# A change to a kernel

A Trainium2 kernel in raw Bass. Each change is traced through the code before it is run; then its result is given, and at the end why.

## The inputs

From the reference program:

~~~python
D_MODEL = 1024
BATCH = 1
SEQ = 512
DEPTH = 2
DEC_BATCH = 8
DEC_SEQ = 8
PAST_LEN = 512
PAGE_SIZE = 128
N_MIXERS = 2
N_FOX_LAYERS = (DEPTH + 1) // 2
N_MLSTM_LAYERS = DEPTH // 2
FOX_HEADS = 16
FOX_HEAD_DIM = D_MODEL // FOX_HEADS
FOX_Q_BLOCK = 128
FOX_IN = 3 * D_MODEL + FOX_HEADS
MLSTM_HEADS = 8
MLSTM_DV = D_MODEL // MLSTM_HEADS
MLSTM_DK = MLSTM_DV // 2
MLSTM_CHUNK = 64
MLSTM_IN = 2 * MLSTM_HEADS * MLSTM_DK + 2 * D_MODEL + 2 * MLSTM_HEADS
MOE_GROUPS = 4
MOE_EXPERTS_PER_GROUP = 8
MOE_EXPERTS = MOE_GROUPS * MOE_EXPERTS_PER_GROUP
MOE_TOP_K = 2
MOE_HIDDEN = 256
RMS_EPS = 1e-6
F32 = jnp.float32
kernel_name = 'hybrid_fox_mlstm_hmoe_step'
~~~

The reference program's inputs, by name, type and shape:

~~~text
x_prompt: float32 [1, 512, 1024]
x_sample: float32 [8, 8, 1024]
cache_k: float32 [1, 40, 128, 16, 64]
cache_v: float32 [1, 40, 128, 16, 64]
cache_logf: float32 [1, 40, 128, 16]
page_table: int32 [8, 4]
state_C: float32 [1, 8, 8, 64, 128]
state_n: float32 [1, 8, 8, 64]
state_m: float32 [1, 8, 8]
norm_mix: float32 [2, 1024]
norm_ffn: float32 [2, 1024]
norm_final: float32 [1024]
fox_w_in: float32 [1, 1024, 3088]
fox_b_f: float32 [1, 16]
fox_w_out: float32 [1, 1024, 1024]
mlstm_w_in: float32 [1, 1024, 3088]
mlstm_b_i: float32 [1, 8]
mlstm_b_f: float32 [1, 8]
mlstm_head_norm: float32 [1, 8, 128]
mlstm_w_out: float32 [1, 1024, 1024]
moe_w_group: float32 [2, 1024, 4]
moe_b_group: float32 [2, 4]
moe_w_router: float32 [2, 1024, 32]
moe_b_router: float32 [2, 32]
moe_w_gate: float32 [2, 32, 1024, 256]
moe_w_up: float32 [2, 32, 1024, 256]
moe_w_down: float32 [2, 32, 256, 1024]
~~~

## The kernel

This version passes the check below. Parts that the changes do not touch are left out, as marked.

~~~python
from contextlib import ExitStack
import numpy as np
import concourse.bass as bass
from concourse import mybir
F32 = mybir.dt.float32
I32 = mybir.dt.int32
U32 = mybir.dt.uint32
ALU = mybir.AluOpType
ACT = mybir.ActivationFunctionType
AX = mybir.AxisListType.X
P = 128
D = 1024
KC = D // P
PROMPT, SB, SS = 512, 8, 8
SAMP = SB * SS
NT = PROMPT // P + 1
TOK = PROMPT + SAMP
ROWS = [P] * (NT - 1) + [SAMP]
FH, FD = 16, 64
PAIRS = FH // 2
PAGE, NPAGE = 128, 4
PAST = PAGE * NPAGE
MH, MK, MV = 8, 64, 128
MPAIRS = MH // 2
# ... lines 25 to 48 left out
FOX_AT, FOX_W = {}, 0
# ... lines 50 to 79 left out
    def __init__(self, eng, sem, base=0):
        self.eng, self.sem, self.base, self.n = eng, sem, base, 0
# ... lines 82 to 89 left out
def trunk(nc, i, o):
    with ExitStack() as ctx:
        def lasting(name):
            return ctx.enter_context(nc.semaphore(name))
# ... lines 94 to 96 left out
        def sem(name):
            while len(taken) <= len(phases):
                taken.append([])
            taken[len(phases)].append(name)
            return sets[len(phases) % 2][len(taken[len(phases)]) - 1]
        def sb(name, shape, dt=F32, where=ctx):
            return where.enter_context(nc.sbuf_tensor(name, shape, dt))
        ps = ctx.enter_context(nc.psum_tensor("ps", [P, 8, 512], F32))
        psf = ps[:].rearrange("p b n -> p (b n)")
        ps2 = ps[:].rearrange("p (c b) n -> p c (b n)", b=2)
        h_dram = [nc.dram_tensor(f"h_rows{n}", (TOK, D), F32, kind="Internal").ap() for n in range(2)]
        y_dram = nc.dram_tensor("expert_rows", (2 * TOK, D), F32, kind="Internal").ap()
        negc_dram = nc.dram_tensor("negc_rows", (FH, PROMPT), F32, kind="Internal").ap()
# ... lines 110 to 112 left out
        x = sb("x", [P, NT, D])
        rows = sb("rows", [P, NT, D])
# ... lines 115 to 124 left out
        ident = const("ident")
        passed = lasting("passed")
        def alone(eng):
            eng.sem_inc(passed, 1)
        filled = lasting("filled")
        def fill_rows(sp):
# ... lines 131 to 136 stand in the diff
                pe.matmul(ps[:, bank, :], ident, const("ones")[:, 0:512], start=True, stop=True)
        def log_sigmoid_act(act, neg_abs, e, u, lnu, bent, rounded, logged):
# ... lines 139 to 154 left out
        def fox():
            dx = ExitStack()
            pages = sb("pages", [1, SB * NPAGE], I32, where=dx)
            arena = sb("fox_arena", [P, FOX_W], where=dx)
            def part(name, w=None):
                at, full = FOX_AT[name]
                return arena[:, at:at + (w or full)]
            qT = part("qT").rearrange("p (c t) -> p c t", c=PAIRS)
            kT = part("kT").rearrange("p (c t) -> p c t", c=PAIRS)
# ... lines 164 to 172 stand in the diff
                         negc_dram[2 * p:2 * p + 2, 0:n].unsqueeze(0).broadcast_to([P, 2, n])).then_inc(landed, 16)
        def mask_rows(pool, tri, p, t, masked):
            own = tri[:, (p + 1) % 2, :, TRI[t] + t * P:TRI[t] + (t + 1) * P]
            pool.tensor_tensor(own, own, const("neg_causal").unsqueeze(1).broadcast_to([P, 2, P]), ALU.add).then_inc(masked, 1)
        def fox_project(pages, arena, qT, kT, v, tri):
# ... lines 178 to 181 left out
            negp = flat[0:FH, SB * (PAST + SS):SB * (PAST + SS) + PROMPT]
            knat = rows
            late = FOX_AT["kpg"][0]
            wblk = arena[:, late:late + 3 * KC * 512].rearrange("p (r c n) -> p r c n", r=3, c=KC)
            late += 3 * KC * 512
            z, neg_abs, e, u, lnu = (arena[0:FH, late + n * TOK:late + (n + 1) * TOK] for n in range(5))
            lf = lnu
            late += 5 * TOK
            lfs = arena[0:FH, late:late + 2 * (PAST + SS)].rearrange("p (u t) -> p u t", u=2)
            late += 2 * (PAST + SS)
            lf_nat = arena[:, late:late + NT * FH].rearrange("p (n h) -> p n h", h=FH)
            late += NT * FH
            lf_pages = arena[:, late:late + SB * NPAGE * FH].rearrange("p (n h) -> p n h", h=FH)
            late += SB * NPAGE * FH
            wf = arena[:, late:late + KC * FH].rearrange("p (c h) -> p c h", c=KC)
            late += KC * FH
            bf = arena[0:FH, late:late + 1]
            assert late < FOX_AT["tri"][0] + FOX_AT["tri"][1] // 2
# ... lines 200 to 203 left out
            w_in = [sem(f"fw_in{s}") for s in range(3)]
# ... lines 205 to 208 left out
            past_in, past_turned, past_kept = lasting("past_in"), sem("past_turned"), sem("past_kept")
# ... lines 210 to 215 left out
            def load_gain(eng, layer, k, landed):
                g = i["norm_ffn" if k else "norm_mix"]
                eng.dma_start(gains[:, 2 * layer + k, :], g[layer, :].rearrange("(p c) -> p c", c=KC)).then_inc(landed, 16)
            def load_block(sp, k):
                b = BLOCKS[k]
                sp.dma_start(wblk[:, k % 3], w_view[:, :, b * 512:b * 512 + 512]).then_inc(w_in[k % 3], 16)
            def sp_(sp):
                for n in range(L):
                    sp.dma_start(x[:, n, :], i["x_prompt"][0, n * P:(n + 1) * P, :]).then_inc(x_in[n], 16)
                sp.dma_start(x[0:SAMP, L, :], i["x_sample"].rearrange("b s d -> (b s) d")).then_inc(x_in[L], 16)
                sp.dma_start(wf, w_view[:, :, 3 * D:3 * D + FH]).then_inc(wf_in, 16)
# ... lines 227 to 276 left out
            def keys(pe, g):
                pe.wait_ge(w_in[g // 4], 16)
# ... lines 279 to 298 left out
            def pe_(pe):
# ... lines 300 to 314 left out
                for g in range(PAIRS):
# ... lines 316 to 321 left out
                    if g == 4:
                        pe.wait_ge(past_in, 16 * SB * NPAGE)
# ... lines 324 to 327 left out
                pe.wait_ge(k_kept, PAIRS)
                pe.wait_ge(past_kept, SB)
                for m in range(2 * L):
                    blk, n = divmod(m, L)
                    if n == 0:
                        pe.wait_ge(w_in[(2 + blk) % 3], 16 * (1 + blk))
# ... lines 334 to 349 left out
                for g in range(PAIRS):
                    pe.wait_ge(w_in[(4 + g // 4) % 3], 32)
# ... lines 352 to 361 left out
            def keep_values(eng, m):
                who = m % 2
                if m < 2 * L:
                    blk, n = divmod(m, L)
                    eng.wait_ge(v_done, m + 1)
                    dst, src = v[:, n, blk * 512:blk * 512 + 512], ps[:, m % 4, :]
                else:
                    blk = m - 2 * L
                    eng.wait_ge(v_done, 2 * L + 1)
                    dst, src = v[0:SAMP, L, blk * 512:blk * 512 + 512], ps[blk * SAMP:(blk + 1) * SAMP, blk, :]
                if who:
                    eng.tensor_copy(dst, src).then_inc(v_kept[1], 1)
                else:
                    eng.activation(dst, src, ACT.Copy).then_inc(v_kept[0], 1)
            def act_(act):
                act.dma_start(cst[:, 0:P], i["consts"][:, 0:P]).then_inc(ident_in, 16)
                load_gain(act, 0, 0, gain_in)
                act.dma_start(pages[:], i["page_table"].rearrange("(o b) n -> o (b n)", o=1)).then_inc(pages_in, 16)
# ... lines 380 to 395 left out
            def dve_(dve):
                dve.memset(sq[:], 1.0).then_inc(zeroed, 1)
                ch = Chain(dve, own)
                def mean(n):
                    dve.wait_ge(squared, n + 1)
                    dve.tensor_scalar(ms[:, n:n + 1], sq[:, n:n + 1], 1.0 / D, EPS, ALU.mult, ALU.add).then_inc(meaned, 1)
# ... lines 402 to 426 left out
                dve.tensor_tensor_scan(negp, const("ones", FH)[:, 0:PROMPT], lf[:, 0:PROMPT], 0.0,
# ... lines 428 to 431 left out
                for b in range(SB):
                    if b >= 2:
                        dve.wait_ge(negs_ready, b - 1)
                    ch.step(dve.tensor_copy(lfs[:, b % 2, PAST:], lf[:, PROMPT + b * SS:PROMPT + (b + 1) * SS]))
# ... lines 436 to 450 left out
                        keep_keys(n)
            phases.append(dict(sp=sp_, pool=pool_, pe=pe_, act=act_, dve=dve_))
# ... lines 453 to 459 stand in the diff
            tri = part("tri").rearrange("p (u h k) -> p u h k", u=2, h=2)
            spread = part("spread")
            sc = part("sc").rearrange("p (u k) -> p u k", u=6)
            flat = rows[:].rearrange("p n d -> p (n d)")
            pT = flat[:, 0:2 * QT_ * PROMPT].rearrange("p (h k q) -> p h k q", h=2, k=QT_)
            pa = ExitStack()
            negm = sb("pa_negmax", [P, 2 * STEPS], where=pa)
            rsum = sb("pa_sum", [P, 2 * STEPS], where=pa)
            rinv = sb("pa_inv", [P, 2 * STEPS], where=pa)
# ... lines 469 to 484 stand in the diff
            tri_in = [[sem(f"tri_in{u}_{t}") for t in range(QT_)] for u in range(2)]
            masked, s_done, m_done = sem("pa_masked"), sem("pa_s_done"), sem("pa_m_done")
            p_ready, t_done, t_kept = sem("pa_p_ready"), sem("pa_t_done"), [sem("pa_t_kept_a"), sem("pa_t_kept_v")]
# ... lines 488 to 494 stand in the diff
            dt_done, dt_kept, dts_kept, zero_d = sem("dt_done"), sem("dt_kept"), sem("dts_kept"), sem("d_zero")
            do_done, dinverted, do_kept, dot_done, dot_kept = (sem("do_done"), sem("d_inverted"), sem("do_kept"),
                                                               sem("dot_done"), sem("dot_kept"))
            PREP = 6
            def sp_(sp):
                def pair_rows(p):
                    for t in range(QT_):
                        if p >= 2:
                            sp.wait_ge(m_done, 2 * (QT_ * (p - 2) + t + 1))
                        tri_rows(sp, tri, p, t, tri_in[p % 2][t])
                def past_rows(b):
                    if b >= 2:
                        sp.wait_ge(dtopped, b - 1)
                    sp.dma_start(dbias[:, b % 2, 0:PAST], negs_dram[:, b, :].unsqueeze(1).broadcast_to([FH, SS, PAST])
                                 ).then_inc(db_in[b % 2], 16)
                pair_rows(1)
                sp.dma_start(negS, negs_new_dram.unsqueeze(1).broadcast_to([FH, SS, SB * SS])).then_inc(dec_in, 16)
                for p in range(2, PAIRS):
                    pair_rows(p)
                    if p - 2 < NPAGE:
# ... lines 515 to 530 stand in the diff
                        pool.wait_ge(tri_in[p % 2][t], 16 * ((p + 1) // 2))
                        mask_rows(pool, tri, p, t, masked)
                masks(1)
                for p in range(2, PAIRS):
                    masks(p)
                    if p - 2 < NPAGE:
                        load_page(pool, i["cache_v"], vpg[0], pages, 0, p - 2, v_in[0])
                pool.wait_ge(masked, QT_ * (PAIRS - 1))
                ch = Chain(pool, dec_own)
                ch(pool.memset(qbd, 0.0))
                for h in range(2):
                    r = slice(h * FD, (h + 1) * FD)
                    for j in range(2):
                        at = 16 * j + 8 * h
                        ch(pool.tensor_copy(qbd[r, :, j:PAIRS:2, at:at + SS].rearrange("d b g s -> d g b s"),
                                            qT[r, j:PAIRS:2, PROMPT:TOK].rearrange("d g (b s) -> d g b s", s=SS)))
# ... lines 547 to 552 stand in the diff
                    pool.tensor_tensor(dbias[:, b % 2, PAST:].rearrange("p (c s) -> p c s", s=SS),
                                       const("dec_mask")[:, b * SAMP:(b + 1) * SAMP].rearrange("p (c s) -> p c s", s=SS),
                                       negS[:, b * SS:(b + 1) * SS].unsqueeze(1).broadcast_to([P, SB, SS]), ALU.add
# ... lines 556 to 565 stand in the diff
                    pe.wait_ge(m_done, 2 * (s - 1))
                for h in range(2):
                    r = slice(h * FD, (h + 1) * FD)
                    mm = pe.matmul(ps[:, 2 * (s % 2) + h, 0:(t + 1) * P], qT[r, p, t * P:(t + 1) * P], kT[r, p, 0:(t + 1) * P],
                                   start=True, stop=True)
                mm.then_inc(s_done, 1)
            def turn_weights(pe, s):
                t = s % QT_
                for h in range(2):
# ... lines 575 to 577 left out
                    for k in range(t + 1):
                        mm = pe.transpose(ps[:, 4 + h, k * P:(k + 1) * P], sc[:, (2 * s + h) % 6, k * P:(k + 1) * P], ident)
                    mm.then_inc(t_done, 1)
            def values(pe, p):
                for h in range(2):
                    pe.wait_ge(t_kept[h], QT_ * (p + 1))
                if p:
                    pe.wait_ge(o_kept, p)
                for k in range(QT_):
                    for h in range(2):
                        mm = pe.matmul(ps[h * FD:(h + 1) * FD, 6, k * P:PROMPT], v[:, k, (2 * p + h) * FD:(2 * p + h + 1) * FD],
                                       pT[:, h, k, k * P:PROMPT], start=(k == 0), stop=(k == QT_ - 1))
                mm.then_inc(pv_done, 1)
                pe.wait_ge(inverted, p + 1)
                for t in range(QT_):
                    for h in range(2):
                        n = 2 * (QT_ * p + t) + h
                        mm = pe.matmul(ps[h * FD:(h + 1) * FD, 7, t * P:(t + 1) * P], rinv[:, n:n + 1].broadcast_to([P, FD]),
                                       ident, start=True, stop=True)
                mm.then_inc(rb_done, 1)
            def d_turn_keys(pe, b, pairs):
                for p in pairs:
                    n = PAIRS * b + p
# ... lines 601 to 607 stand in the diff
                if b:
                    pe.wait_ge(dot_kept, 2 * b)
                else:
                    pe.wait_ge(o_kept, PAIRS)
                for g in range(NPAGE):
                    pe.transpose(ps[:, 6, g * P:(g + 1) * P], pr[:, b % 2, g * P:(g + 1) * P], ident)
                pe.transpose(ps[0:SAMP, 7, 0:P], pr[:, b % 2, PAST:W], ident).then_inc(dt_done, 1)
# ... lines 615 to 626 stand in the diff
            def d_scores(pe, b):
                for u in range(2):
                    pe.wait_ge(kt_kept[u], 4 * b + 4)
                if b:
                    pe.wait_ge(dtopped, b)
                else:
                    pe.wait_ge(dec_own, PREP)
                    for h in range(2):
                        pe.wait_ge(t_kept[h], STEPS)
# ... lines 636 to 642 left out
            def d_turn_out(pe, b):
                pe.wait_ge(do_kept, b + 1)
                for t in range(2):
                    mm = pe.transpose(ps[:, 6, t * P:(1 + t) * P], d_o[:, t * P:(t + 1) * P], ident)
                mm.then_inc(dot_done, 1)
            def pe_(pe):
                scores(pe, 0)
# ... lines 650 to 663 stand in the diff
                    if b < SB:
                        d_turn_keys(pe, b, range(4, PAIRS))
# ... lines 666 to 671 left out
            def keep_turned(eng, s, h):
                p, t = divmod(s, QT_)
                eng.wait_ge(t_done, 2 * s + h + 1)
                if p and t == 0:
                    eng.wait_ge(pv_done, p)
                dst = pT[:, h, 0:t + 1, t * P:(t + 1) * P]
                src = ps[:, 4 + h, 0:(t + 1) * P].rearrange("p (k q) -> p k q", q=P)
                if h:
                    eng.tensor_copy(dst, src).then_inc(t_kept[1], 1)
                else:
                    eng.activation(dst, src, ACT.Copy).then_inc(t_kept[0], 1)
            def act_(act):
                def soft(s):
                    t = s % QT_
                    for h in range(2):
                        n = 2 * s + h
                        act.wait_ge(m_done, n + 1)
                        act.activation(sc[:, n % 6, 0:(t + 1) * P], sc[:, n % 6, 0:(t + 1) * P], ACT.Exp, bias=negm[:, n:n + 1],
                                       scale=-1.0, accum_out=rsum[:, n:n + 1]).then_inc(p_ready, 1)
                def keep_spread(p):
                    act.wait_ge(rb_done, p + 1)
                    if p:
                        act.wait_ge(o_kept, p)
                    act.activation(spread, ps[:, 7, :], ACT.Copy).then_inc(rb_kept, 1)
                for s in range(STEPS + 3):
                    if 2 <= s < STEPS + 2:
# ... lines 698 to 702 left out
                def d_keep_keys(b, p):
                    act.wait_ge(kt_done, PAIRS * b + p + 1)
                    if p == 0:
                        if b:
                            act.wait_ge(ds_done, b)
                        else:
                            act.wait_ge(pv_done, PAIRS)
                    act.activation(KT_[:, p, :], ps[:, p % 4, :], ACT.Copy).then_inc(kt_kept[0], 1)
                def d_soft(b):
                    act.wait_ge(dtopped, b + 1)
                    act.activation(pr[:, b % 2, :], pr[:, b % 2, :], ACT.Exp, bias=dnegtop[:, b:b + 1], scale=-1.0,
                                   accum_out=dtotal[:, b:b + 1]).then_inc(dp_ready, 1)
                def d_keep_weights(b):
                    act.wait_ge(dt_done, b + 1)
                    if b:
                        act.wait_ge(do_done, b)
# ... lines 719 to 732 left out
            def dve_(dve):
                def maximum(s):
# ... lines 735 to 738 left out
                    dve.wait_ge(s_done, s + 1)
                    for h in range(2):
# ... lines 741 to 743 left out
                        dve.tensor_tensor_reduce(sc[:, n % 6, 0:w], ps[:, 2 * (s % 2) + h, 0:w], tri[:, (p + 1) % 2, h, TRI[t]:TRI[t] + w],
                                                 -1.0, -NEG, ALU.add, ALU.min, negm[:, n:n + 1]).then_inc(m_done, 1)
# ... lines 746 to 749 left out
                def output(p):
                    dve.wait_ge(rb_kept, p + 1)
                    dve.tensor_tensor(turned[:, p, 0:PROMPT], ps[:, 6, :], spread, ALU.mult).then_inc(o_kept, 1)
                for s in range(STEPS + 3):
                    if 2 <= s < STEPS + 2:
# ... lines 755 to 757 left out
                    if s < STEPS:
# ... lines 759 to 761 left out
                dve.memset(prT[SAMP:P, NPAGE, :], 0.0).then_inc(zero_d, 1)
                dve.wait_ge(zero_d, 1)
                def d_keep_keys(b, p):
# ... lines 765 to 770 stand in the diff
                    dve.wait_ge(db_ready, b + 1)
                    dve.wait_ge(db_in[b % 2], 16 * (b // 2 + 1))
                    if b >= 2:
                        dve.wait_ge(dt_done, b - 1)
                    dve.tensor_tensor_reduce(pr[:, b % 2, :], psf[:, 4 * 512:4 * 512 + W], dbias[:, b % 2, :], -1.0, -NEG,
                                             ALU.add, ALU.min, dnegtop[:, b:b + 1]).then_inc(dtopped, 1)
# ... lines 777 to 779 left out
                def d_keep_new_weights(b):
                    dve.wait_ge(dt_done, b + 1)
                    if b:
                        dve.wait_ge(do_done, b)
                    dve.tensor_copy(prT[0:SAMP, NPAGE, :], ps[0:SAMP, 7, 0:P]).then_inc(dts_kept, 1)
                def d_keep_out(b):
                    dve.wait_ge(do_done, b + 1)
# ... lines 787 to 790 left out
                def d_place(b):
                    dve.wait_ge(dot_done, b + 1)
                    for h in range(2):
                        r = slice(h * FD, (h + 1) * FD)
                        src = ps[r, 6, SS * h:SS * h + SS]
                        src = bass.AP(src.tensor, src.offset, [src.ap[0], [32, 4], [P + 16, 2], [1, SS]])
                        dve.tensor_copy(turned[r, :, PROMPT + b * SS:PROMPT + (b + 1) * SS].rearrange("d (g t) q -> d g t q", t=2),
                                        src).then_inc(dot_kept, 1)
# ... lines 799 to 814 left out
                    if b < SB:
                        d_maximum(b)
# ... lines 817 to 823 stand in the diff
            L = NT - 1
            SLOTS = 3
# ... lines 826 to 832 stand in the diff
            sg, hid = spare[:, 4 * D:4 * D + HID], spare[:, 4 * D + HID:4 * D + 2 * HID]
            wr = sb(tag + "wr", [P, KC, SLOT], where=mx)
# ... lines 835 to 855 left out
            more_row = sb(tag + "more_row", [P, 2, MORE // 2], U32, where=mx)
            held = [gu[n // 4][:].rearrange("p h k c n -> p (h k c n)")[:, n % 4 * 2 * D:(n % 4 + 1) * 2 * D] for n in range(NT)]
# ... lines 858 to 864 stand in the diff
            cleared_, wr_in, lg_done, lT_kept, lg_turned = (sem(tag + "cleared"), sem(tag + "wr_in"), sem(tag + "lg_done"),
                                                            sem(tag + "lT_kept"), sem(tag + "lg_turned"))
            own, to_exp, exped = sem(tag + "own"), sem(tag + "to_exp"), sem(tag + "exped")
            both_ready, rank_done, sel_ready, src_done = sem(tag + "both"), sem(tag + "rank"), sem(tag + "sel"), sem(tag + "src")
# ... lines 869 to 871 left out
            x_in = [lasting(tag + f"x_in{u}") for u in range(2)]
            y_out = [lasting(tag + f"y_out{u}") for u in range(2)]
# ... lines 874 to 879 left out
            more_w, more_x = sem(tag + "more_w"), lasting(tag + "more_x")
            more_out = lasting(tag + "more_out")
# ... lines 882 to 884 left out
            def load_gate_up(sp, p):
                for half in range(2):
                    for k, name in enumerate(("moe_w_gate", "moe_w_up")):
                        sp.dma_start(gu[p % SLOTS][:, half, k],
                                     i[name][layer, 2 * p + half].rearrange("(p c) n -> p c n", c=KC)).then_inc(gu_in[p % SLOTS], 16)
            def load_gate_up_part(sp, p, u):
                cs = slice(u * KC // 2, (u + 1) * KC // 2)
                for half in range(2):
                    for k, name in enumerate(("moe_w_gate", "moe_w_up")):
                        sp.dma_start(gu[p % SLOTS][:, half, k, cs, :],
                                     i[name][layer, 2 * p + half].rearrange("(p c) n -> p c n", c=KC)[:, cs, :]).then_inc(fine_in[p][u], 16)
            def wait_gate_up(pe, p, c):
# ... lines 897 to 899 left out
                elif c == 0:
                    pe.wait_ge(gu_in[p % SLOTS], 64 * sum(q not in FINE for q in range(p % SLOTS, p + 1, SLOTS)))
            def load_down(sp, p):
                for half in range(2):
                    sp.dma_start(wd[p % SLOTS][:, half],
                                 i["moe_w_down"][layer, 2 * p + half].rearrange("(p c) n -> p c n", c=2)).then_inc(down_in[p % SLOTS], 16)
            def keep_row_tile(sp, n):
# ... lines 907 to 913 stand in the diff
                sp.dma_start(wr[:, :, GROUPS:LG], i["moe_w_router"][layer].rearrange("(p c) n -> p c n", c=KC)).then_inc(wr_in, 16)
                sp.dma_start(lb[0:GROUPS, :], i["moe_b_group"][layer:layer + 1, :].rearrange("a n -> n a"), allow_slow_non_contiguous=True).then_inc(wr_in, 16)
                sp.dma_start(lb[GROUPS:LG, :], i["moe_b_router"][layer:layer + 1, :].rearrange("a n -> n a"), allow_slow_non_contiguous=True).then_inc(wr_in, 16)
# ... lines 917 to 928 left out
                for p in range(SLOTS, STATIC + 1):
# ... lines 930 to 933 left out
                    elif p < STATIC:
# ... lines 935 to 940 left out
                with sp.If(live > 0):
                    for q in range(MORE // 2):
                        with sp.If(live > 2 * q):
                            sp.wait_ge(y_done, STATIC + q)
                            for half in range(2):
                                e = sp.value_load(ctl[0:1, 2 * q + half:2 * q + half + 1], min_val=0, max_val=EXP - 1)
                                for k, name in enumerate(("moe_w_gate", "moe_w_up")):
                                    sp.dma_start(gu[0][:, half, k], i[name][layer, bass.ds(e, 1)].rearrange("a (p c) n -> p (a c) n", c=KC)
# ... lines 949 to 952 left out
                for n in range(NT):
                    sp.dma_start(held[n][0:ROWS[n], :], y_dram[2 * n * P:2 * (n * P + ROWS[n]), :].rearrange("(p j) d -> p (j d)", j=2)
                                 ).then_inc(back_in[layer][n], 16)
            def rows_of(k, p):
                return row[:, k, p:p + 1] if p < STATIC else more_row[:, k, p - STATIC:p - STATIC + 1]
            def gather(pool, p, s, landed):
                pool.indirect_dma_start(xg[:, s, :], None, h_dram[layer], bass.IndirectOffsetOnAxis(ap=rows_of(0, p), axis=0),
# ... lines 960 to 965 left out
            def pool_(pool):
# ... lines 967 to 985 left out
                with pool.If(live > 0):
                    for q in range(MORE // 2):
                        with pool.If(live > 2 * q):
                            pool.wait_ge(xt_done, STATIC + q)
                            gather(pool, STATIC + q, 0, more_x)
                            scatter(pool, STATIC + q, 0, more_out)
# ... lines 992 to 998 stand in the diff
                        for half in range(2):
                            mm = pe.matmul(ps[:, 2 * n + half, :], turned[:, c, n * P:(n + 1) * P],
# ... lines 1001 to 1004 left out
                for c in range(KC):
                    for half in range(2):
                        mm = pe.matmul(ps[half * SAMP:(half + 1) * SAMP, half, :], turned[:, c, PROMPT:TOK],
                                       w[:, c, half * 512:half * 512 + 512], start=(c == 0), stop=(c == KC - 1))
                mm.then_inc(multiplied, 1)
            def flip(pe, n):
# ... lines 1011 to 1014 left out
                elif n < L:
# ... lines 1016 to 1018 left out
                for c in range(KC):
                    mm = pe.transpose(ps2[:, (1, 2, 1, 2, 0)[n], c * P:c * P + r], rows[0:r, n, c:D:KC], ident[0:r, 0:r])
# ... lines 1021 to 1189 left out
            def mean(dve, n):
                dve.wait_ge(squared, n + 1)
                dve.tensor_scalar(ms[:, n:n + 1], sq[:, n:n + 1], 1.0 / D, EPS, ALU.mult, ALU.add).then_inc(meaned, 1)
# ... lines 1193 to 1307 left out
                dve.wait_ge(y_done, p + 1)
                dve.tensor_copy(y[:, s, 512:1024], ps[:, 6, :]).then_inc(y_kept_v, 1)
# ... lines 1310 to 1315 stand in the diff
                        mean(dve, n - 1)
                mean(dve, L - 1)
# ... lines 1318 to 1347 left out
        def combine(dve, layer, n, combined):
            r = ROWS[n]
            dve.wait_ge(back_in[layer][n], 16)
# ... lines 1351 to 1355 left out
        def mlstm_project(qT, kT, knat, vaug, og, nat, carryb, C, qs, ws, tri01, negg_dram, small):
# ... lines 1357 to 1380 left out
            w_in = [sem(f"mw_in{s}") for s in range(3)]
            wg_in, hn_in, wg_zero = sem("mwg_in"), sem("mhn_in"), sem("mwg_zero")
            q_done, k_done, q_kept, k_kept = sem("mq_done"), sem("mk_done"), sem("mq_kept"), sem("mk_kept")
            v_done, v_kept, o_done, o_kept = sem("mv_done"), sem("mv_kept"), sem("mo_done"), sem("mo_kept")
# ... lines 1385 to 1392 left out
            def load_block(sp, k):
                b = BLOCKS[k]
                sp.dma_start(wblk[:, k % 3], w_view[:, :, b * 512:b * 512 + 512]).then_inc(w_in[k % 3], 16)
            def sp_(sp):
# ... lines 1397 to 1423 left out
                sp.dma_start(ws[R], negg_dram[:, PROMPT:TOK].unsqueeze(0).broadcast_to([SAMP, MH, SAMP])).then_inc(gs_in, 16)
# ... lines 1425 to 1469 left out
            def turn_gates(pe):
# ... lines 1471 to 1482 left out
                pe.transpose(ps[:, 7, 32:32 + SB * MPAIRS], nT, ident[0:SB * MPAIRS, 0:SB * MPAIRS]).then_inc(nat_done, 1)
# ... lines 1484 to 1491 left out
            def wide(pe, first, done, kept):
                for m in range(2 * L):
                    blk, n = divmod(m, L)
                    k = first + blk
                    if n == 0:
                        pe.wait_ge(w_in[k % 3], 16 * (k // 3 + 1))
# ... lines 1498 to 1526 left out
            def pe_(pe):
                idle_products(pe, 6, 5)
                for n, r in enumerate(ROWS):
# ... lines 1530 to 1541 left out
                    if n == 3:
                        pe.wait_ge(w_in[0], 16)
# ... lines 1544 to 1547 left out
                for g in range(1, 8):
                    k = g // 4
                    if g % 4 == 0:
                        pe.wait_ge(w_in[k], 16)
# ... lines 1552 to 1561 left out
            def act_(act):
# ... lines 1563 to 1584 left out
                for m in range(2 * L):
                    blk, n = divmod(m, L)
                    act.wait_ge(o_done, m + 1)
                    act.activation(og[:, n, blk * 512:blk * 512 + 512], ps[:, m % 4, :], ACT.Sigmoid).then_inc(o_kept, 1)
# ... lines 1589 to 1592 left out
                for blk in range(2):
                    act.activation(og[0:SAMP, L, blk * 512:blk * 512 + 512], ps[blk * SAMP:(blk + 1) * SAMP, 4 + blk, :], ACT.Sigmoid
                                   ).then_inc(o_kept, 1)
# ... lines 1596 to 1599 left out
            def dve_(dve):
                ch = Chain(dve, own)
                dve.memset(wg[:], 0.0).then_inc(wg_zero, 1)
                def mean(n):
                    dve.wait_ge(squared, n + 1)
                    dve.tensor_scalar(ms[:, n:n + 1], sq[:, n:n + 1], 1.0 / D, EPS, ALU.mult, ALU.add).then_inc(meaned, 1)
# ... lines 1606 to 1680 left out
                for k in range(2 * L):
                    blk, n = divmod(k, L)
                    dve.wait_ge(o_kept, k + 1)
                    part = og[:, n, blk * 512:blk * 512 + 512]
                    dve.tensor_tensor(part, part, hnorm[:, blk * 512:blk * 512 + 512], ALU.mult).then_inc(gated, 1)
# ... lines 1686 to 1691 left out
                for blk in range(2):
                    dve.wait_ge(o_kept, 2 * L + blk + 1)
                    part = og[0:SAMP, L, blk * 512:blk * 512 + 512]
                    dve.tensor_tensor(part, part, hnorm[0:SAMP, blk * 512:blk * 512 + 512], ALU.mult).then_inc(gated, 1)
                ch.wait()
            phases.append(dict(sp=sp_, pool=pool_, pe=pe_, act=act_, dve=dve_, clears="act"))
        def mlstm():
            mx = ExitStack()
            qT = sb("mqT", [P, MPAIRS, TOK], where=mx)
            kT = sb("mkT", [P, MPAIRS, TOK], where=mx)
# ... lines 1702 to 1717 left out
        def gate_rows_in(sp, tri, p, k, negg_dram, landed):
            n = PROMPT - k * P
            sp.dma_start(tri[:, :, LATER[k]:LATER[k] + n],
                         negg_dram[2 * p:2 * p + 2, k * P:PROMPT].unsqueeze(0).broadcast_to([P, 2, n])).then_inc(landed, 16)
# ... lines 1722 to 1724 left out
        def mlstm_cells(qT, kT, knat, vaug, og, nat, carryb, C, qs, ws, tri01, negg_dram):
# ... lines 1726 to 1731 left out
            tri = [tri01[:, 0], tri01[:, 1], tri23[:, 0], tri23[:, 1]]
# ... lines 1733 to 1745 left out
            s_done, e_ready, w_ready = sem("m2_s"), sem("m2_e"), sem("m2_w")
# ... lines 1747 to 1841 left out
            def score_steps(pe, p, step):
# ... lines 1843 to 1854 left out
                mm.then_inc(s_done, 1)
# ... lines 1856 to 1919 left out
            def pe_(pe):
# ... lines 1921 to 1939 left out
                pe.transpose(ps[0:NN, 7, 0:P], nn[:], ident).then_inc(nn_turned, 1)
# ... lines 1941 to 1971 left out
            def keep_flipped(act, p):
                act.wait_ge(f_done, p + 1)
                act.activation(turned[:, 2 * p:2 * p + 2, 0:PROMPT], ps[:, 2:4, :], ACT.Copy).then_inc(f_kept, 1)
# ... lines 1975 to 2001 left out
            def weigh(dve, p, step):
                bank, n = (0, 2, 0)[step], (512, 384, 384)[step]
                dve.wait_ge(s_done, 3 * p + step + 1)
# ... lines 2005 to 2081 left out
        def finish():
# ... lines 2083 to 2089 left out
            def sp_(sp):
                sp.dma_start(gl[:], i["norm_final"].rearrange("(a d) -> a d", a=1).broadcast_to([P, D])).then_inc(gl_in, 16)
# ... lines 2092 to 2104 left out
            def mean(dve, n):
                dve.wait_ge(squared, n + 1)
                dve.tensor_scalar(ms[:, n:n + 1], sq[:, n:n + 1], 1.0 / D, EPS, ALU.mult, ALU.add).then_inc(meaned, 1)
# ... lines 2108 to 2179 left out
~~~

## The check

Each version is built for the chip and then run in the instruction-level simulator with its race detector on. The run must end, and the outputs must be finite and agree with the reference within bounds. A version can fail by a data race, a semaphore race, a deadlock, NaN or inf, wrong values, a read of memory that it has not written, or a refusal by the build. The simulator fills memory that was never written with NaN and refuses most reads of bytes that still belong to an earlier tile.

## Change 1, to the kernel above

~~~diff
--- before.py
+++ after.py
@@ -131,6 +131,8 @@
             for row in range(0, 2 * TOK, P):
                 sp.dma_start(y_dram[row:row + P, :], x[:, 0, :]).then_inc(filled, 16)
         back_in = [[lasting(f"back_in{layer}_{n}") for n in range(NT)] for layer in range(2)]
+        w0_in, x_again = [lasting(f"w0_in{c}") for c in range(KC)], lasting("x_again")
+        W0_AT = 2 * 8 * D - SB * NPAGE
         back = []
         def idle_products(pe, count, bank):
             for _ in range(count):
@@ -164,9 +166,10 @@
             v = part("v").rearrange("p (n d) -> p n d", n=NT)
             tri = part("tri").rearrange("p (u h k) -> p u h k", u=2, h=2)
             fox_project(pages, arena, qT, kT, v, tri)
-            fox_attention(part, qT, kT, v, pages)
+            w0 = arena[:, W0_AT:W0_AT + KC * D].rearrange("p (c d) -> p c d", d=D)
+            fox_attention(part, qT, kT, v, pages, w0)
             dx.close()
-            out_and_experts(0, i["fox_w_out"][0])
+            out_and_experts(0, i["fox_w_out"][0], w0)
         def tri_rows(sp, tri, p, t, landed):
             n = (t + 1) * P
             sp.dma_start(tri[:, (p + 1) % 2, :, TRI[t]:TRI[t] + n],
@@ -453,7 +456,7 @@
         def load_page(sp, cache, dst, pages, b, g, landed):
             page = sp.value_load(pages[0:1, NPAGE * b + g:NPAGE * b + g + 1], min_val=0, max_val=cache.shape[1] - 1)
             sp.dma_start(dst[:, g, :], cache[0, bass.ds(page, 1)].rearrange("a p h d -> p (a h d)")).then_inc(landed, 16)
-        def fox_attention(part, qT, kT, v, pages):
+        def fox_attention(part, qT, kT, v, pages, w0):
             QT_ = NT - 1
             STEPS = PAIRS * QT_
             W = PAST + SAMP
@@ -469,16 +472,17 @@
             dnegtop = sb("dnegtop", [P, SB], where=pa)
             dtotal = sb("dtotal", [P, SB], where=pa)
             drinv = sb("drinv", [P, SB], where=pa)
-            kpg = [part("kpg"), part("qT", NPAGE * D)]
-            vpg = [part("vpg"), part("kT", NPAGE * D)]
-            kpg = [t.rearrange("p (g n) -> p g n", g=NPAGE) for t in kpg]
-            vpg = [t.rearrange("p (g n) -> p g n", g=NPAGE) for t in vpg]
+            kpg = [part("kpg").rearrange("p (g n) -> p g n", g=NPAGE), x[:, 0:NPAGE, :],
+                   part("qT", NPAGE * D).rearrange("p (g n) -> p g n", g=NPAGE)]
+            vpg = [t.rearrange("p (g n) -> p g n", g=NPAGE)
+                   for t in (part("vpg"), part("kT", NPAGE * D), part("sc", NPAGE * D))]
+            RING = len(kpg)
             dbias = part("dbias").rearrange("p (u k) -> p u k", u=2)
             qbd = part("qbd").rearrange("p (b h c) -> p b h c", b=SB, h=PAIRS)
             kS = part("kS").rearrange("p (h t) -> p h t", h=PAIRS)
             negS = part("negS")
             KT_ = flat[:, 0:PAIRS * PAST].rearrange("p (c t) -> p c t", c=PAIRS)
-            later = part("tri")
+            later = part("tri")[:, 6 * PROMPT:]
             pr = later[:, 0:2 * W].rearrange("p (u k) -> p u k", u=2)
             prT = later[:, 2 * W:2 * W + (NPAGE + 1) * P].rearrange("p (g q) -> p g q", q=P)
             d_o = later[:, 2 * W + (NPAGE + 1) * P:2 * W + (NPAGE + 1) * P + 4 * FD]
@@ -488,7 +492,8 @@
             inverted, pv_done, rb_done, rb_kept, o_kept = (sem("pa_inverted"), sem("pa_pv_done"), sem("pa_rb_done"),
                                                             sem("pa_rb_kept"), sem("pa_o_kept"))
             dec_in, dec_own = sem("dec_in"), sem("dec_own")
-            k_in, v_in, db_in = [sem("dk_in0"), sem("dk_in1")], [lasting("dv_in0"), lasting("dv_in1")], [sem("db_in0"), sem("db_in1")]
+            k_in, v_in = [sem(f"dk_in{u}") for u in range(RING)], [lasting(f"dv_in{u}") for u in range(RING)]
+            db_in = [sem("db_in0"), sem("db_in1")]
             kt_done, kt_kept = sem("dkt_done"), [sem("dkt_kept_a"), sem("dkt_kept_v")]
             ds_done, dtopped, dp_ready = sem("ds_done"), sem("d_topped"), sem("dp_ready")
             db_ready = sem("db_ready")
@@ -515,16 +520,33 @@
                         load_page(sp, i["cache_k"], kpg[0], pages, 0, p - 2, k_in[0])
                     else:
                         past_rows(p - 2 - NPAGE)
-                for b in range(1, SB):
-                    if b == 1:
-                        sp.wait_ge(s_done, STEPS)
-                        sp.wait_ge(dec_own, PREP)
-                    else:
+                    if p >= PAIRS - NPAGE:
+                        load_page(sp, i["cache_k"], kpg[1], pages, 1, p - PAIRS + NPAGE, k_in[1])
+                def keys_in(b):
+                    for g in range(NPAGE):
+                        load_page(sp, i["cache_k"], kpg[b % RING], pages, b, g, k_in[b % RING])
+                sp.wait_ge(s_done, STEPS)
+                sp.wait_ge(dec_own, PREP)
+                keys_in(2)
+                for b in range(2, SB):
+                    if b + 1 < SB:
                         sp.wait_ge(kt_done, PAIRS * (b - 1))
-                    for g in range(NPAGE):
-                        load_page(sp, i["cache_k"], kpg[b % 2], pages, b, g, k_in[b % 2])
-                    if b >= 2:
-                        past_rows(b)
+                        keys_in(b + 1)
+                    past_rows(b)
+                def w_chunk(c):
+                    sp.dma_start(w0[:, c, :], i["fox_w_out"][0][c * P:(c + 1) * P, :]).then_inc(w0_in[c], 16)
+                sp.wait_ge(kt_done, PAIRS * (SB - 1))
+                w_chunk(0)
+                w_chunk(1)
+                sp.wait_ge(do_done, SB - 1)
+                for c in range(2, 6):
+                    w_chunk(c)
+                sp.wait_ge(dtopped, SB)
+                w_chunk(6)
+                w_chunk(7)
+                sp.wait_ge(kt_done, PAIRS * SB)
+                for n in range(NT - 1):
+                    sp.dma_start(x[:, n, :], i["x_prompt"][0, n * P:(n + 1) * P, :]).then_inc(x_again, 16)
             def pool_(pool):
                 def masks(p):
                     for t in range(QT_):
@@ -547,6 +569,9 @@
                 ch(pool.tensor_copy(kS, kT[:, :, PROMPT:TOK]))
                 assert ch.n == PREP
                 pool.wait_ge(dec_in, 16)
+                def values_in(b):
+                    for g in range(NPAGE):
+                        load_page(pool, i["cache_v"], vpg[b % RING], pages, b, g, v_in[b % RING])
                 for b in range(SB):
                     if b >= 2:
                         pool.wait_ge(dtopped, b - 1)
@@ -556,10 +581,12 @@
                                        ).then_inc(db_ready, 1)
                     if b == 1:
                         pool.wait_ge(s_done, STEPS)
-                    if b >= 2:
+                        values_in(1)
+                        pool.wait_ge(o_kept, PAIRS)
+                        values_in(2)
+                    if b >= 2 and b + 1 < SB:
                         pool.wait_ge(do_done, b - 1)
-                    for g in range(NPAGE if b else 0):
-                        load_page(pool, i["cache_v"], vpg[b % 2], pages, b, g, v_in[b % 2])
+                        values_in(b + 1)
             def scores(pe, s):
                 p, t = divmod(s, QT_)
                 if s >= 2:
@@ -601,7 +628,7 @@
                     if n >= 4:
                         pe.wait_ge(kt_kept[p % 2], (n - 4) // 2 + 1)
                     for g in range(NPAGE):
-                        mm = pe.transpose(ps[:, p % 4, g * P:(g + 1) * P], kpg[b % 2][:, g, p * P:(p + 1) * P], ident)
+                        mm = pe.transpose(ps[:, p % 4, g * P:(g + 1) * P], kpg[b % RING][:, g, p * P:(p + 1) * P], ident)
                     mm.then_inc(kt_done, 1)
             def d_turn_weights(pe, b):
                 pe.wait_ge(dp_ready, b + 1)
@@ -615,12 +642,12 @@
             def d_values(pe, b):
                 pe.wait_ge(dt_kept, b + 1)
                 pe.wait_ge(dts_kept, b + 1)
-                pe.wait_ge(v_in[b % 2], 64 * (b // 2 + 1))
+                pe.wait_ge(v_in[b % RING], 64 * (b // RING + 1))
                 if b:
                     pe.wait_ge(do_kept, b)
                 for k in range(NPAGE + 1):
                     for g in range(4):
-                        src = vpg[b % 2][:, k, :] if k < NPAGE else v[:, NT - 1, :]
+                        src = vpg[b % RING][:, k, :] if k < NPAGE else v[:, NT - 1, :]
                         mm = pe.matmul(ps[32 * g:32 * g + 32, 7, P:P + 4 * FD], prT[:, k, 32 * g:32 * g + 32],
                                        src[:, 4 * FD * g:4 * FD * (g + 1)], start=(k == 0), stop=(k == NPAGE))
                 mm.then_inc(do_done, 1)
@@ -650,14 +677,17 @@
                 for s in range(STEPS + 2):
                     if s + 1 < STEPS:
                         scores(pe, s + 1)
+                    if s == STEPS + 1:
+                        pe.wait_ge(m_done, 2 * STEPS)
+                        pe.wait_ge(k_in[0], 64)
+                        d_turn_keys(pe, 0, range(0, 4))
                     if s >= 5 and s % QT_ == 1:
                         values(pe, (s - 5) // QT_)
                     if 1 <= s <= STEPS:
                         turn_weights(pe, s - 1)
-                pe.wait_ge(m_done, 2 * STEPS)
                 for b in range(SB + 1):
-                    if b < SB:
-                        pe.wait_ge(k_in[b % 2], 64 * (b // 2 + 1))
+                    if 0 < b < SB:
+                        pe.wait_ge(k_in[b % RING], 64 * (b // RING + 1))
                         d_turn_keys(pe, b, range(0, 4))
                     if b:
                         d_turn_weights(pe, b - 1)
@@ -765,6 +795,8 @@
                     dve.wait_ge(kt_done, PAIRS * b + p + 1)
                     if b and p == 1:
                         dve.wait_ge(ds_done, b)
+                    elif p == 1:
+                        dve.wait_ge(pv_done, PAIRS)
                     dve.tensor_copy(KT_[:, p, :], ps[:, p % 4, :]).then_inc(kt_kept[1], 1)
                 def d_maximum(b):
                     dve.wait_ge(ds_done, b + 1)
@@ -817,7 +849,7 @@
                 d_place(SB - 1)
             phases.append(dict(sp=sp_, pool=pool_, pe=pe_, act=act_, dve=dve_))
             pa.close()
-        def out_and_experts(layer, w_dram):
+        def out_and_experts(layer, w_dram, w_early=None):
             tag = f"moe{layer}_"
             mx = ExitStack()
             gain = gains[:, 2 * layer + 1, :]
@@ -826,7 +858,7 @@
             gu = [sb(tag + f"gu{s}", [P, 2, 2, KC, HID], where=mx) for s in range(SLOTS)]
             wd = [sb(tag + f"wd{s}", [P, 2, 2, D], where=mx) for s in range(SLOTS - 1)]
             wd.append(rows[:, 0:4, :].rearrange("p (h m) d -> p h m d", h=2))
-            w = gu[2][:].rearrange("p h k c n -> p (h k c n)").rearrange("p (c d) -> p c d", d=D)
+            w = w_early if w_early is not None else gu[2][:].rearrange("p h k c n -> p (h k c n)").rearrange("p (c d) -> p c d", d=D)
             xT = rows[:, L, :].rearrange("p (c t) -> p c t", t=P)
             spare = turned[:].rearrange("p c t -> p (c t)")
             xg, y = (spare[:, k * D:(k + 2) * D].rearrange("p (s d) -> p s d", s=2) for k in (0, 2))
@@ -858,7 +890,7 @@
             back.append(held)
             ef = sb(tag + "ef", [1, MORE + 1], where=mx)
             ctl = sb(tag + "ctl", [1, MORE + 1], I32, where=mx)
-            w_in = [sem(tag + f"w_in{c}") for c in range(KC)]
+            w_in = [sem(tag + f"w_in{c}") for c in range(KC)] if layer else w0_in
             multiplied, added = sem(tag + "multiplied"), sem(tag + "added")
             squared, meaned, rooted = sem(tag + "squared"), sem(tag + "meaned"), sem(tag + "rooted")
             scaled, flipped, gained, kept = sem(tag + "scaled"), sem(tag + "flipped"), sem(tag + "gained"), sem(tag + "kept")
@@ -907,7 +939,7 @@
                 sp.wait_ge(scaled, n + 1)
                 sp.dma_start(h_dram[layer][n * P:n * P + ROWS[n], :], rows[0:ROWS[n], n, :]).then_inc(kept, 16)
             def sp_(sp):
-                for c in range(KC):
+                for c in range(KC if layer else 0):
                     sp.dma_start(w[:, c, :], w_dram[c * P:(c + 1) * P, :]).then_inc(w_in[c], 16)
                 sp.wait_ge(cleared_, 2)
                 sp.dma_start(wr[:, :, 0:GROUPS], i["moe_w_group"][layer].rearrange("(p c) n -> p c n", c=KC)).then_inc(wr_in, 16)
@@ -992,7 +1024,8 @@
                             pool.wait_ge(more_out, 16 * q + 16)
                 pool.sem_inc(scattered, 1)
             def multiply_out(pe):
-                idle_products(pe, 4, 0)
+                if layer:
+                    idle_products(pe, 4, 0)
                 for c in range(KC):
                     pe.wait_ge(w_in[c], 16)
                     for n in range(L):
@@ -1310,6 +1343,8 @@
             def dve_(dve):
                 dve.memset(lT[:, TOK:], 0.0).then_inc(lT_kept, 1)
                 dve.memset(both[:, NT, :], 0.0).then_inc(both_ready, 1)
+                if layer == 0:
+                    dve.wait_ge(x_again, 16 * (NT - 1))
                 for n in range(L):
                     add_tile(dve, n)
                     if n:
~~~

### Trace

1. Hunks in order.
- H1: new lasting semaphores `w0_in[0..7]`, `x_again`; `W0_AT = 16384 - 32 = 16352`.
- H2: `w0 = arena[:, 16352:24544]`, passed to attention and to `out_and_experts(0)` after `dx.close()`.
- H3: signature of `fox_attention`.
- H4: key ring becomes kpg, `x[:, 0:4]`, qT; value ring becomes vpg, kT, sc; RING = 3; `later` moves 3072 words into tri.
- H5: three `k_in`, three `v_in`.
- H6: SP loads keys one batch earlier, loads `w0` in three groups, reloads `x`.
- H7, H8: Pool `values_in`, one batch earlier.
- H9, H10: `b % RING` in `d_turn_keys`, `d_values`.
- H11: batch 0 key transposes (banks 0-3) move ahead of `values(pe, 7)`.
- H12: DVE waits `pv_done` for b = 0.
- H13-H18: `w` and `w_in` chosen by layer; layer 0 drops its loads and idle products; DVE waits `x_again`.

2. Key ring. Slot 0 holds b = 0, 3, 6; slot 1 (x) holds 1, 4, 7; slot 2 (qT) holds 2, 5. `keys_in(b + 1)` waits `kt_done >= 8(b - 1)`: at b = 2 that is 8, batch 0 turned, and batch 3 enters slot 0; at b = 4 it is 24, batch 2 turned, batch 5 enters slot 2; at b = 6 it is 40, batch 4 turned, batch 7 enters slot 1. PE waits `64 * (b // 3 + 1)`: 64 for b = 1, 2; 128 for 3, 4, 5; 192 for 6, 7. The next load on a slot is issued only after the transposes behind that wait, so no later DMA can fill the count. `keys_in(2)` into qT keeps the old waits `s_done >= STEPS` and `dec_own >= PREP`. The counts agree.

3. Batch 1 keys into `x`, at p = 4..7, have no wait of their own. Does anything read `x[:, 0:4]` then? The projection phase reads it for the norm, one phase earlier. `fill_rows` also reads it: `sp.dma_start(y_dram[row:row + P, :], x[:, 0, :]).then_inc(filled, 16)`, nine DMAs on a lasting semaphore. The Trainium skill, "DMA: Bandwidth & Descriptors", states that completion is not FIFO per issuing engine. The call of `fill_rows` and the wait on `filled` are left out. The question stays open.

4. Reload of `x`. It waits `kt_done >= 64`, after the batch 7 transposes, the last reads of slot 1. DVE in layer 0 waits `x_again >= 64` for four DMAs before `add_tile`; only those four increment it. Tile 4 of `x` is never overwritten. Later readers shown go through the sum. Closed by the H18 wait.

5. Value ring. Slot 0: b = 0, 3, 6; slot 1 (kT): 1, 4, 7; slot 2 (sc): 2, 5. `values_in(1)` keeps `s_done >= STEPS`, and the `kS` copy from kT is in the Pool chain. `values_in(2)` overwrites sc, last read by `turn_weights(pe, 31)`. It waits `o_kept >= 8`, which follows `rb_kept`, `rb_done` and `values(pe, 7)`; that call waits `t_kept[h] >= 32`, which follows `t_done` of step 31. Ordered. Size: `sc` has six slots of at least 512 words, 3072, while `part("sc", 4096)` may run past it. The words beyond belong to later arena parts, and the `FOX_AT` table is left out. `values_in(b + 1)` waits `do_done >= b - 1`: at b = 2, batch 0 is consumed before batch 3; at b = 6, batch 4 before batch 7. Waits 64, 128, 192 match.

6. Cycles on Pool and SP. Pool stalls at b = 1 on `o_kept >= 8` after giving `db_ready` 2; the prompt outputs need only `masked`, given earlier. At b = 2 Pool waits `do_done >= 1`, which needs `d_maximum(0)` and slot 0 values, both available. `db_ready` for batch 3 comes after `do_done >= 1`, and `d_values(0)` runs in PE trip b = 1, needing no later bias. For b = 2 to 6 SP issues `past_rows(b)` after `kt_done >= 8(b - 1)` as before. No cycle appears.

7. H11 at s = 33. `values(pe, (33 - 5) // 4 = 7)` runs at the same s, after the new transposes. Banks 0-3 are last read by `maximum`; `m_done >= 64` covers them. With n = 0..3 < 4 there is no `kt_kept` wait, so PE does not stall before `values`, which uses banks 6 and 7. ACT keeps `pv_done >= PAIRS` at p = 0. `KT_` aliases `pT` in `flat`; the new `dve.wait_ge(pv_done, PAIRS)` stands before DVE's first copy `KT_[:, 1, :]`; p = 3 follows on the same engine. ACT and DVE read banks 0/2 and 1/3. This closes.

8. `later` offset. It needs 2·576 + 640 + 256 = 2048 words from 3072, so tri must hold 5120. Tri is 2 × 2 × (128 + 256 + 384 + 512 = 1280) = 5120: exact fit. The new range lies in u = 1. The last pair p = 7 uses u = 0, p = 6 uses u = 1. `pr`, `prT`, `d_o` writes all follow `maximum(31)` on DVE or depend on it. The memset of `prT[SAMP:P, NPAGE, :]` stays on DVE after the prompt loop.

9. `w0` placement. Words 16352..24544; the 32 subtracted equals the 32 words of `pages` allocated before `arena`, so the range starts 16384 words into the freed space, after `gu[0]` and `gu[1]` (8192 words each), where `gu[2]` is allocated. The old `w` was `gu[2]`, so the waits guarding its reuse still concern these bytes, provided the allocator reuses addresses so. The bytes are written and read under the name `arena`. Whether an access after `dx.close()` is accepted is builder behaviour; `held`, kept in `back` and read in `combine`, looks similar, but that does not settle it.

10. `w0` against live arena parts. Chunks 0-1 wait `kt_done >= 56` (batch 6 turned, kpg free), chunks 2-5 wait `do_done >= 7` (batch 6 values, vpg free), chunks 6-7 wait `dtopped >= 8` (dbias and scores free). That pattern fits kpg's upper half, vpg, then dbias and neighbours. With qT 4608, kT 4608, v 5120 the sum is 14336, so kpg would span 14336..18432, vpg to 22528; chunks 0-1 end at 18400, chunks 2-5 at 22496. SP waits accumulate, so each chunk's 32-word overlap backwards is covered. Chunks 6-7 reach 24544; they must miss `d_o`, `prT`, `pr`. If tri began at 22528, `later` moved by 3072 starts at 25600, clear of them. The table is left out, so this remains inference.

11. Layer 0 out-projection waits `w0_in[c] >= 16`, one DMA each, lasting. The removed idle products carry no waits. Layer 1 is unchanged.

12. Weighing. Every printed count, ring wait and PSUM hand-over closes. The riskiest new accesses are the `x` page loads against `fill_rows` and `w0` over live arena parts, the latter guarded by `sp.wait_ge(kt_done, PAIRS * (SB - 1))`, `do_done` and `dtopped`. A data race or a stale-tile refusal from unseen layout lines is possible, not shown. The forecast is a pass.

Verdict before the run: it passes the check (chance of passing: 66 in 100).

### Result

The version passed the check. It also gave the right result on a Trainium2 chip.

## Why change 1 passed

A near version read memory that it had not written, or went out of bounds:

~~~text
RuntimeError: Attempt to read data for sbuf tensor moe0_gu2 (id: 27) accessed memory that's potentially conflicting with
  - fox_arena (line 103, 
~~~

From that version to this one:

~~~diff
--- before.py
+++ after.py
@@ -170,5 +170,5 @@
             fox_attention(part, qT, kT, v, pages, w0)
             dx.close()
-            out_and_experts(0, i["fox_w_out"][0])
+            out_and_experts(0, i["fox_w_out"][0], w0)
         def tri_rows(sp, tri, p, t, landed):
             n = (t + 1) * P
@@ -850,5 +850,5 @@
             phases.append(dict(sp=sp_, pool=pool_, pe=pe_, act=act_, dve=dve_))
             pa.close()
-        def out_and_experts(layer, w_dram):
+        def out_and_experts(layer, w_dram, w_early=None):
             tag = f"moe{layer}_"
             mx = ExitStack()
@@ -859,5 +859,5 @@
             wd = [sb(tag + f"wd{s}", [P, 2, 2, D], where=mx) for s in range(SLOTS - 1)]
             wd.append(rows[:, 0:4, :].rearrange("p (h m) d -> p h m d", h=2))
-            w = gu[2][:].rearrange("p h k c n -> p (h k c n)").rearrange("p (c d) -> p c d", d=D)
+            w = w_early if w_early is not None else gu[2][:].rearrange("p h k c n -> p (h k c n)").rearrange("p (c d) -> p c d", d=D)
             xT = rows[:, L, :].rearrange("p (c t) -> p c t", t=P)
             spare = turned[:].rearrange("p c t -> p (c t)")
~~~

The most fragile place is the hand-over of the layer 0 output weights across `dx.close()`. `w_chunk` writes them during attention into `w0 = arena[:, W0_AT:W0_AT + KC * D]`, under the name `fox_arena`, and `for c in range(KC if layer else 0)` removes the layer 0 load into `gu[2]`.

The near version still read `w` through `gu[2]`. In layer 0 nothing had written `moe0_gu2` under that name before the out-projection matmuls, likely the refused readers. The message says so: a read of `moe0_gu2` conflicts with `fox_arena`, which also shows that the two share bytes. The message fits the rule of the check: the simulator refuses most reads of bytes that still belong to an earlier tile. In the kernel before the change, `sp.dma_start(w[:, c, :], ...)` wrote `gu[2]` first, so the same view was legal.

The lines that keep it right are `out_and_experts(0, i["fox_w_out"][0], w0)` and `w = w_early if w_early is not None else gu[2]...`: writer and reader both use `arena`, ordered by `pe.wait_ge(w_in[c], 16)` with `w_in` being `w0_in`. The near version on a chip is not run; if `W0_AT` matches the address of `gu[2]` exactly, it would likely have read the same bytes.

The trace in hindsight. One supposition in step 10 does not fit the printed code. Step 9 decided it: "written and read under the name `arena`" is what the near version lacked. Its address sum, 16352 + 32 = 16384 words, assumed how the allocator reuses space; the message confirms overlap with `moe0_gu2`, and the pass shows that access after `dx.close()` is accepted. Steps 3, 5, 8 and 10 rested on left-out lines: the wait on `filled`, the `FOX_AT` table, the sizes of sc and tri. Step 8's "exact fit" of 5120 words is such a guess. The pass with the race detector shows no fault at those places; the arena layout guessed in step 10 stays unconfirmed. Its supposition that tri begins at 22528 cannot hold together with its other guesses: with kpg at 14336, `late` in `fox_project` reaches 14336 + 12288 + 2880 + 1040 + 80 + 512 + 128 = 31264, and the assert `late < FOX_AT["tri"][0] + FOX_AT["tri"][1] // 2` then needs a tri of 5120 words to begin above 28704.

To carry over. When a load is moved into an earlier phase and lands in another tensor's space, check that the later reader uses the name under which the bytes were written, and that it waits on the semaphore of the moved load.
